# A change to a kernel

A Trainium2 kernel in raw Bass. Each change is traced through the code before it is run; then its result is given, and at the end why.

## The inputs

From the reference program:

~~~python
D_MODEL = 1024
BATCH = 1
SEQ = 512
DEPTH = 1
DEC_BATCH = 1
DEC_SEQ = 1024
PAST_LEN = 128
A_WIDTH = D_MODEL
A_GROUPS = 8
A_GROUP_CH = A_WIDTH // A_GROUPS
CHUNK = 128
HEAD_DIM = 128
N_Q_HEADS = D_MODEL // HEAD_DIM
N_KV_HEADS = 2
WINDOW = 128
BLOCK = 128
ROPE_THETA = 10000.0
Q_W = N_Q_HEADS * HEAD_DIM
KV_W = N_KV_HEADS * HEAD_DIM
IN_W = 2 * A_WIDTH + Q_W + 2 * KV_W + 2 * D_MODEL
SPLITS = (A_WIDTH, 2 * A_WIDTH, 2 * A_WIDTH + Q_W, 2 * A_WIDTH + Q_W + KV_W,
          2 * A_WIDTH + Q_W + 2 * KV_W, 2 * A_WIDTH + Q_W + 2 * KV_W + D_MODEL)
N_GROUPS = 4
EXPERTS_PER_GROUP = 8
N_EXPERTS = N_GROUPS * EXPERTS_PER_GROUP
TOP_K = 2
D_EXPERT = 512
MOE_BLOCK = 128
EPS = 1e-6
NEG = -1e30
kernel_name = "hybrid_sgmlp_swa_hmoe_encoder"
_drawn_inputs = setup_inputs
def setup_inputs(seed: int = 0) -> dict:
    key = jax.random.key(seed)
    ks = jax.random.split(key, 24)
    f32 = jnp.float32
    L = DEPTH
    def nrm(k, shape, scale):
        return jax.random.normal(k, shape, f32) * scale
    def gain(k, shape):
        return 1.0 + 0.01 * jax.random.normal(k, shape, f32)
    return {
        "x_prompt": nrm(ks[0], (BATCH, SEQ, D_MODEL), 1.0),
        "x_sample": nrm(ks[1], (DEC_BATCH, DEC_SEQ, D_MODEL), 1.0),
        "norm_mix_g": gain(ks[2], (L, D_MODEL)),
        "w_in": nrm(ks[3], (L, D_MODEL, IN_W), D_MODEL ** -0.5),
        "norm_v_g": gain(ks[4], (L, A_WIDTH)),
        "w_spatial": nrm(ks[5], (L, A_GROUPS, CHUNK, CHUNK), CHUNK ** -0.5),
        "b_spatial": 1.0 + nrm(ks[6], (L, A_GROUPS, CHUNK), 0.02),
        "q_norm_g": gain(ks[7], (L, HEAD_DIM)),
        "k_norm_g": gain(ks[8], (L, HEAD_DIM)),
        "sink": nrm(ks[9], (L, N_Q_HEADS), 0.5),
        "w_proj_a": nrm(ks[10], (L, A_WIDTH, D_MODEL), A_WIDTH ** -0.5),
        "w_proj_b": nrm(ks[11], (L, Q_W, D_MODEL), Q_W ** -0.5),
        "w_out": nrm(ks[12], (L, D_MODEL, D_MODEL), D_MODEL ** -0.5),
        "norm_ffn_g": gain(ks[13], (L, D_MODEL)),
        "w_router_group": nrm(ks[14], (L, D_MODEL, N_GROUPS), D_MODEL ** -0.5),
        "b_router_group": nrm(ks[15], (L, N_GROUPS), 0.01),
        "w_router_expert": nrm(ks[16], (L, D_MODEL, N_EXPERTS), D_MODEL ** -0.5),
        "b_router_expert": nrm(ks[17], (L, N_EXPERTS), 0.01),
        "w_gate_e": nrm(ks[18], (L, N_EXPERTS, D_MODEL, D_EXPERT), D_MODEL ** -0.5),
        "w_up_e": nrm(ks[19], (L, N_EXPERTS, D_MODEL, D_EXPERT), D_MODEL ** -0.5),
        "w_down_e": nrm(ks[20], (L, N_EXPERTS, D_EXPERT, D_MODEL), D_EXPERT ** -0.5),
    }
def setup_inputs(seed=0):
    import zlib
    import numpy as np
    out = dict(_drawn_inputs(seed))
    spreads = {}
    factors = {'norm_mix_g': 2.896,
     'norm_v_g': 4.546,
     'b_spatial': 3.83,
     'q_norm_g': 8.0,
     'k_norm_g': 8.0,
     'sink': 8.0,
     'norm_ffn_g': 2.959,
     'b_router_group': 26.302,
     'b_router_expert': 3.642}
    for name, (base, spread) in spreads.items():
        noise = np.random.default_rng([zlib.crc32(name.encode()), seed]).standard_normal(out[name].shape)
        drawn = base * np.exp(spread * noise) if base else spread * noise
        out[name] = __import__('jax').numpy.asarray(drawn.astype(out[name].dtype))
    for name, factor in factors.items():
        out[name] = (out[name] * factor).astype(out[name].dtype)
    return out
~~~

## The kernel

This version passes the check below. Parts that the changes do not touch are left out, as marked.

~~~python
from contextlib import ExitStack
import numpy as np
import concourse.bass as bass
from concourse import mybir
F32 = mybir.dt.float32
F32R = mybir.dt.float32r
I32 = mybir.dt.int32
ALU = mybir.AluOpType
ACT = mybir.ActivationFunctionType
AX_X = mybir.AxisListType.X
P = 128
D = 1024
KT = D // P
HD = 128
NH, NKV = 8, 2
REP = NH // NKV
S_PROMPT, S_SAMPLE = 512, 1024
T = S_PROMPT + S_SAMPLE
G = 512
NG = T // G
GT = G // P
NT = T // P
N_GROUPS, EPG = 4, 8
NE = N_GROUPS * EPG
DE = 512
CAP = T
MAXB = 2 * T // P + NE
NTAB = MAXB + 8
EPS = 1e-6
NEG = -1e30
BIG = 3e38
U0, V0, Q0, K0, VA0, GA0, GB0 = 0, 1024, 2048, 3072, 3328, 3584, 4608
PANELS = [("w_in", K0, 256), ("w_in", VA0, 256), ("w_in", Q0, 512), ("w_in", Q0 + 512, 512),
# ... lines 34 to 37 left out
PK, PVA, PQ, PGB, PPB, PV, PU, PGA, PPA, POUT = 0, 1, 2, 4, 6, 8, 10, 12, 14, 16
NP = len(PANELS)
NQ = 4
QPG = NP * NQ
NRAW = 3
NU = NH * GT
SCALE = float(HD) ** -0.5
def mixers(nc, a):
    with ExitStack() as ctx:
        base = nc.sbuf_base + (-nc.sbuf_base) % 64
        arena = {"at": base}
        def place(name, shape, dt, at=None):
            size = int(np.prod(shape[1:])) * 4
            if at is None:
                at = arena["at"]
                arena["at"] += size + (-size) % 32
            return nc.alloc_sbuf_tensor_at(name, shape, dt, offset=at)[...], at
# ... lines 55 to 109 left out
        main = [ctx.enter_context(nc.psum_tensor(f"main{i}", [P, 512], F32)) for i in range(4)]
        aux = [ctx.enter_context(nc.psum_tensor(f"aux{i}", [P, 512], F32)) for i in range(4)]
        def sem(name):
            return ctx.enter_context(nc.semaphore(name))
# ... lines 114 to 131 left out
        x2_done, y_out = sem("x2_done"), sem("y_out")
        pool_step, dve_step, settled = sem("pool_step"), sem("dve_step"), sem("settled")
        def quarter(i):
            p, q = divmod(i % QPG, NQ)
            name, c, n = PANELS[p]
            src = a[name][256 * q:256 * q + 256, c:c + n].rearrange("(k p) c -> p k c", p=P)
            buf = raw[i % NRAW][:, 0:2 * n].rearrange("p (k c) -> p k c", k=2)
            return src, buf, w_hi[p % 2][:, 2 * q:2 * q + 2, 0:n], w_lo[p % 2][:, 2 * q:2 * q + 2, 0:n]
        with nc.Block() as block:
            @block.sync
            def _(sp):
                sp.dma_start(ident, a["ident"]).then_inc(const_in, 16)
                sp.dma_start(g_mix, a["norm_mix_g"]).then_inc(const_in, 16)
                for i in range(NRAW):
                    src, buf, _, _ = quarter(i)
                    sp.dma_start(buf, src).then_inc(raw_in[i], 16)
                sp.dma_start(g_v, a["norm_v_g"]).then_inc(const_in, 16)
                for dst, name, n in ((gq, "q_norm_g", HD), (gk, "k_norm_g", HD), (sink, "sink", NH)):
                    sp.dma_start(dst, a[name].to_broadcast([P, n])).then_inc(const_in, 16)
                with sp.Fori(0, NG) as g:
                    for i in range(QPG):
                        sp.wait_ge(w_split, g * QPG + (i + 1))
                        src, buf, _, _ = quarter(i + NRAW)
                        sp.dma_start(buf, src).then_inc(raw_in[(i + NRAW) % NRAW], 16)
                sp.wait_ge(w_split, NG * QPG + 1)
                src, buf, _, _ = quarter(NRAW)
                sp.dma_start(buf, src).then_inc(raw_in[0], 16)
            @block.tensor
            def _(pe):
# ... lines 161 to 167 left out
                def take(b, g, reader, per, n):
                    if last[b] is not None:
                        sem_, per_, n_ = last[b]
                        pe.wait_ge(sem_, g * per_ + n_)
                    last[b] = (reader, per, n)
                    return aux[b]
                def transpose_h(g, k, ahead):
                    bank = take(k % 4, g, hT_done, KT, ahead * KT + k + 1)
                    for t in range(GT):
                        mm = pe.transpose(bank[:, t * P:(t + 1) * P], xn[:, t, k * P:(k + 1) * P], ident)
                    mm.then_inc(hT_ps, 1)
                def transpose_halo(g, ahead):
                    for b in range(2):
                        bank = take(b, g, hx_done, 2, 2 * ahead + b + 1)
                        for k in range(4):
                            c = (4 * b + k) * P
                            mm = pe.transpose(bank[:, k * P:(k + 1) * P], xh[:, c:c + P], ident)
                        mm.then_inc(hx_ps, 1)
# ... lines 186 to 197 left out
                def token_major(bank, stat_hi, stat_lo, p, side=None):
                    n = PANELS[p][2]
                    hi, lo = w_hi[p % 2], w_lo[p % 2]
                    for k in range(KT):
                        pe.matmul(bank[:, 0:n], stat_hi(k), hi[:, k, 0:n], start=(k == 0), stop=False)
                        pe.matmul(bank[:, 0:n], stat_hi(k), lo[:, k, 0:n], start=False, stop=False)
                        mm = pe.matmul(bank[:, 0:n], stat_lo(k), hi[:, k, 0:n], start=False, stop=(k == KT - 1))
                    return mm
# ... lines 206 to 214 left out
                def kT_tile(g, t):
                    pe.wait_ge(head_roped, g * 13 + (t + 1))
                    bank = take(2 + t % 2, g, kT_done, 5, t + 1)
                    for h in range(NKV):
                        mm = pe.transpose(bank[:, h * P:(h + 1) * P], kn[:, t, h * P:(h + 1) * P], ident)
                    mm.then_inc(kT_ps, 1)
                def qT_tile(g, i):
                    pe.wait_ge(head_roped, g * 13 + (5 + i + 1))
                    bank = take(2 + i % 2, g, qT_done, 8, i + 1)
                    for h in range(4):
                        mm = pe.transpose(bank[:, h * P:(h + 1) * P], qn[:, i // GT, i % GT, h * P:(h + 1) * P], ident)
                    mm.then_inc(qT_ps, 1)
# ... lines 227 to 254 left out
                def spatial(g, c):
                    bank = take(c % 4, g, mixed_ready, KT, c + 1)
                    for n in range(GT):
                        mm = pe.matmul(bank[:, n * P:(n + 1) * P], vn[:, n, c * P:(c + 1) * P], wsT[:, c, :],
                                       start=True, stop=True)
                    mm.then_inc(sp_ps, 1)
                first = list(last)
                with pe.Fori(0, NG) as g:
                    for p in range(NP):
# ... lines 264 to 297 left out
                                def side(i, p=p, j=j):
                                    attend(g, 16 * (p - PGB) + 4 * j + i)
# ... lines 300 to 315 left out
                        if p in (PK, PVA):
                            if p == PK:
                                pe.wait_ge(hx_done, g * 2 + 2)
                            bank = take(p, g, *((head_normed, 13, 5) if p == PK else (va_done, 5, 5)))
                            token_major(bank, lambda k: hx_hi[:, k, :], lambda k: hx_lo[:, k, :], p).then_inc(halo_ready, 1)
                        if p == PVA:
                            kT_tile(g, 4)
# ... lines 323 to 385 left out
                def copy_kT(g, t):
                    act.wait_ge(kT_ps, g * 5 + (t + 1))
                    b = 2 + t % 2
                    act.activation(kT[:, :, (t + 1) * P:(t + 2) * P], aux[b][:, 0:2 * P].rearrange("p (h q) -> p h q", h=2),
                                   ACT.Copy).then_inc(kT_done, 1)
                def copy_qT(g, i):
                    act.wait_ge(qT_ps, g * 8 + (i + 1))
                    b, q, t = 2 + i % 2, i // GT, i % GT
                    act.activation(qT[:, 4 * q:4 * q + 4, t * P:(t + 1) * P], aux[b][:].rearrange("p (h q) -> p h q", h=4),
                                   ACT.Copy).then_inc(qT_done, 1)
                def round_a(g, c):
                    act.wait_ge(a_ready, g * KT + (c + 1))
                    act.activation(aT_hi[:, c, :], tmp[c % 2], ACT.Copy).then_inc(a_hi_done, 1)
                def round_m(g, c):
                    act.wait_ge(m_ready, g * KT + (c + 1))
                    act.activation(m_hi[:, c, :], tmp[c % 2], ACT.Copy).then_inc(m_hi_done, 1)
# ... lines 402 to 472 left out
            def _(dve):
                def split_lo(g, i):
                    _, buf, hi, lo = quarter(i)
                    dve.wait_ge(w_hi_done, g * QPG + (i + 1))
                    dve.tensor_tensor(lo, buf, hi.bitcast(F32), ALU.subtract).then_inc(w_split, 1)
                def prep(n, k):
                    if k < 0:
                        dve.wait_ge(rsx_ready, n + 1)
                        for t in range(GT):
                            dve.tensor_scalar(xn[:, t, :], xn[:, t, :], rsx[:, t:t + 1], None, ALU.mult).then_inc(xn_ready, 1)
                        dve.tensor_scalar(xh, xh, rsx[:, 4:5], None, ALU.mult).then_inc(xn_ready, 1)
                    elif k < KT:
                        dve.wait_ge(hT_hi_done, n * KT + (k + 1))
# ... lines 486 to 503 left out
                for k in range(-1, KT + 2):
                    prep(0, k)
                def head_norm(g, i, bank, n, dst):
                    h = n // HD
                    dve.wait_ge(sq_ready, g * 13 + (i + 1))
                    dve.reduce_sum(ssq[:, 0:h], sq[:, 0:n].rearrange("p (h d) -> p h d", h=h), AX_X).then_inc(ssq_ready, 1)
                    dve.wait_ge(rsq_ready, g * 13 + (i + 1))
                    dve.tensor_tensor(dst, bank[:, 0:n].rearrange("p (h d) -> p h d", h=h),
                                      rsq[:, 0:h].unsqueeze(2).to_broadcast([P, h, HD]), ALU.mult).then_inc(head_normed, 1)
# ... lines 513 to 552 left out
                def a_lo(g, c):
                    dve.wait_ge(a_hi_done, g * KT + (c + 1))
                    dve.tensor_tensor(aT_lo[:, c, :], tmp[c % 2], aT_hi[:, c, :].bitcast(F32),
                                      ALU.subtract).then_inc(a_done, 1)
                with dve.Fori(0, NG) as g:
                    for p in range(NP):
# ... lines 559 to 561 left out
                        if p == PU:
                            dve.wait_ge(rsv_ready, g + 1)
                            for t in range(GT):
                                dve.tensor_scalar(vn[:, t, :], vn[:, t, :], rsv[:, t:t + 1], None, ALU.mult).then_inc(vn_ready, 1)
                        for j in range(4):
                            split_lo(g, NQ * (p + 1) + j)
# ... lines 568 to 615 left out
            def _(pool):
                def settle():
                    pool.sem_inc(settled, 1)
                def rms(out, ss, n, width, link):
                    settle()
                    pool.tensor_scalar(out, ss, 1.0 / width, EPS, ALU.mult, ALU.add).then_inc(pool_step, 1)
                    pool.wait_ge(pool_step, link())
                    return pool.tensor_tensor(out, out, half[:, 0:n], ALU.pow)
                counted = {"n": 0, "per": 0}
                def link_at(g, base):
                    def link():
                        counted["n"] += 1
                        return g * PER_BODY + (base + counted["n"])
                    return link
                PREP_STEPS = 1
                PER_BODY = 13 * 4 + 2 + 1
                def load_group(n, row, halo):
                    pool.dma_start(xn, a["x_all"][bass.ds(row, G), :].rearrange("(t p) d -> p t d", p=P)).then_inc(x_in, 16)
                    pool.dma_start(xh, a["x_all"][bass.ds(halo, P), :]).then_inc(xh_in, 16)
                    pool.dma_start(rope, a["rope"][bass.ds(n * P, P), :].rearrange("p (t c f) -> p t c f", t=5, c=2)).then_inc(table_in, 16)
                    pool.dma_start(mask, a["mask"][bass.ds(n * P, P), :].rearrange("p (m k) -> p m k", m=3)).then_inc(table_in, 16)
                pool.dma_start(ws, a["w_spatial"].rearrange("g p q -> p g q")).then_inc(ws_in, 16)
                pool.memset(half, -0.5).then_inc(const_set, 1)
# ... lines 639 to 644 left out
                with pool.Fori(0, NG) as g:
                    link = link_at(g, PREP_STEPS)
                    def rope_heads(i, t, n, gain, dst):
                        h = n // HD
                        pool.wait_ge(ssq_ready, g * 13 + (i + 1))
# ... lines 650 to 668 left out
                    def weigh(s):
                        if 0 <= s < NU:
                            pool.wait_ge(rden_ready, g * NU + (s + 1))
                            settle()
                            pool.tensor_scalar(pr[s % 3], pr[s % 3], stat[:, s % 4, 5:6], 1.0, ALU.mult,
                                               ALU.mult).then_inc(p_ready, 1)
# ... lines 675 to 712 left out
                    settle()
                    pool.dma_start(x2, a["x_all"][bass.ds(g * G, G), :].rearrange("(t p) d -> p t d", p=P)).then_inc(x2_in, 16)
                    load_group(g + 1, g * G + G, g * G + 2 * G)
                    pool.wait_ge(ssx_ready, g * 5 + 10)
                    rms(rsx[:, 0:5], ssx[:, 0:5], 5, D, link).then_inc(rsx_ready, 1)
                    for t in range(GT):
                        pool.wait_ge(x2_done, g * 8 + (8 + 4 + t + 1))
                        settle()
                        for dst in (a["y"], a["x2s"]):
                            pool.dma_start(dst[bass.ds(g * G + t * P, P), :], x2[:, t, :]).then_inc(y_out, 16)
                    pool.wait_ge(y_out, g * 2 * GT * 16 + 2 * GT * 16)
                assert counted["n"] == PER_BODY, counted
def route(nc, a):
    with ExitStack() as ctx:
        def sb(name, shape, dt=F32):
            return ctx.enter_context(nc.sbuf_tensor(name, shape, dt))[...]
        def sem(name):
            return ctx.enter_context(nc.semaphore(name))
# ... lines 731 to 752 left out
        A = [sb(f"r_A{k}", [P, NT, NE]) for k in range(2)]
# ... lines 754 to 761 left out
        bi = sb("r_bi", [1, NTAB])
        cmp_, cmpe = sb("r_cmp", [1, NTAB, NE]), sb("r_cmpe", [1, NTAB, NE])
        be, bs, bb = sb("r_be", [1, NTAB]), sb("r_bs", [1, NTAB]), sb("r_bb", [1, NTAB])
        tab = sb("r_tab", [1, 3, NTAB], I32)
        bank = [ctx.enter_context(nc.psum_tensor(f"r_ps{i}", [P, 512], F32)) for i in range(8)]
        const_in, x_in, zero_set, set_done, ids_done, pads_out, slots_set = (
            sem("r_const_in"), [sem(f"r_x_in{i}") for i in range(NG)], sem("r_zero_set"), sem("r_set_done"),
# ... lines 769 to 773 left out
        step, pstep, ent_ready, tab_ready, list_out, tab_out = (
            sem("r_step"), sem("r_pstep"), sem("r_ent_ready"), sem("r_tab_ready"), sem("r_list_out"), sem("r_tab_out"))
        with nc.Block() as block:
            @block.sync
            def _(sp):
                for dst, name in ((ident, "ident"), (g_ffn, "norm_ffn_g"), (upper, "upper")):
                    sp.dma_start(dst, a[name]).then_inc(const_in, 16)
                sp.dma_start(w_r[:, :, 0:N_GROUPS], a["w_router_group"].rearrange("(k p) c -> p k c", p=P)).then_inc(const_in, 16)
                sp.dma_start(w_r[:, :, N_GROUPS:], a["w_router_expert"].rearrange("(k p) c -> p k c", p=P)).then_inc(const_in, 16)
                sp.dma_start(bias[:, 0:N_GROUPS], a["b_router_group"].to_broadcast([P, N_GROUPS])).then_inc(const_in, 16)
                sp.dma_start(bias[:, N_GROUPS:], a["b_router_expert"].to_broadcast([P, NE])).then_inc(const_in, 16)
                sp.dma_start(cst, a["counts"].to_broadcast([P, 2 * (EPG + NE)]).rearrange("p (a b) -> p a b", a=2)).then_inc(const_in, 16)
                sp.dma_start(bi, a["blocks"]).then_inc(const_in, 16)
                for r in range(NG):
                    sp.dma_start(x[:, r * GT:(r + 1) * GT, :],
                                 a["x2s"][r * G:(r + 1) * G, :].rearrange("(t p) d -> p t d", p=P)).then_inc(x_in[r], 16)
                sp.wait_ge(zero_set, 1)
                for dst in (a["y"], a["x2s"]):
                    sp.dma_start(dst[T:T + P, :], zero).then_inc(pads_out, 16)
                sp.wait_ge(tab_ready, 1)
                sp.dma_start(a["table"], tab).then_inc(tab_out, 16)
                sp.wait_ge(tab_out, 16)
                sp.wait_ge(pads_out, 32)
            @block.tensor
            def _(pe):
                pe.wait_ge(const_in, 9 * 16)
                def transposes(r, k):
                    pe.wait_ge(x_in[r], 16)
                    n = r * KT + k
                    if n >= 4:
                        pe.wait_ge(t_done, n - 3)
                    for t in range(GT):
                        mm = pe.transpose(bank[n % 4][:, t * P:(t + 1) * P], x[:, r * GT + t, k * P:(k + 1) * P], ident)
                    mm.then_inc(t_ps, 1)
                def products(r):
                    pe.wait_ge(t_done, (r + 1) * KT)
                    for t in range(GT):
                        for k in range(KT):
                            mm = pe.matmul(bank[4 + r][:, 64 * t:64 * t + N_GROUPS + NE], h2T[:, r % 2, k, t * P:(t + 1) * P],
                                           w_r[:, k, :], start=(k == 0), stop=(k == KT - 1))
                    mm.then_inc(l_ps, 1)
                for r in range(NG):
                    for k in range(KT):
                        transposes(r, k)
                    products(r)
                pe.wait_ge(A_ready, 1)
                pe.wait_ge(set_done, 1)
                flat = Asum.rearrange("p t e -> p (t e)")
                pe.matmul(bank[0][:, 0:NT * NE], upper, flat, start=True, stop=True)
                pe.matmul(bank[1][:, 0:NT * NE], ones, flat, start=True, stop=True).then_inc(rank_ps, 1)
            @block.scalar
            def _(act):
                act.wait_ge(const_in, 9 * 16)
                for r in range(NG):
                    act.wait_ge(x_in[r], 16)
                    for k in range(KT):
                        n = r * KT + k
                        act.wait_ge(t_ps, n + 1)
                        if r == 2 and k == 0:
                            act.wait_ge(l_ps, 1)
                        act.activation(h2T[:, r % 2, k, :], bank[n % 4][:], ACT.Copy, scale=g_ffn[:, k:k + 1]).then_inc(t_done, 1)
                        if k % 2:
                            t = r * GT + k // 2
                            if t:
                                act.wait_ge(sq_done, t)
                            act.activation(junk, x[:, t, :], ACT.Square, accum_out=ss[:, t:t + 1]).then_inc(sq_done, 1)
                act.wait_ge(gsub_ready, 1)
                act.activation(eg, s4, ACT.Exp).then_inc(eg_done, 1)
                act.wait_ge(dif_ready, 1)
                act.activation(ratio, dif, ACT.Exp).then_inc(ratio_done, 1)
            @block.vector
            def _(dve):
                n = [0]
                def link(ins):
                    n[0] += 1
                    ins.then_inc(step, 1)
                    dve.wait_ge(step, n[0])
                def over(ap, n_):
                    return ap.unsqueeze(2).to_broadcast([P, NT, n_])
                def across(ap):
                    return ap.unsqueeze(1).to_broadcast([P, NT, ap.shape[-1]])
                dve.memset(zero, 0.0).then_inc(zero_set, 1)
# ... lines 856 to 868 left out
                def first_max(vals, width, top, scratch, onehot):
                    link(dve.tensor_reduce(top, vals, AX_X, ALU.max))
                    link(dve.tensor_tensor(scratch, vals, over(top, width), ALU.is_equal))
                    link(dve.scalar_tensor_tensor(out=scratch, in0=scratch, scalar=-100.0, in1=across(cst[:, 0, 0:width]),
                                                  op0=ALU.mult, op1=ALU.add))
                    link(dve.tensor_reduce(pick, scratch, AX_X, ALU.min))
                    link(dve.tensor_tensor(onehot, across(cst[:, 1, 0:width]), over(pick, width), ALU.is_equal))
# ... lines 876 to 919 left out
                link(dve.tensor_reduce(bs, cmpe, AX_X, ALU.max))
                link(dve.tensor_scalar(be, be, float(NE - 1), None, ALU.min))
                link(dve.tensor_tensor(bb, bi, bs, ALU.subtract))
                link(dve.tensor_scalar(bb, bb, float(P), None, ALU.mult))
                link(dve.scalar_tensor_tensor(out=bb, in0=be, scalar=float(CAP), in1=bb, op0=ALU.mult, op1=ALU.add))
                link(dve.tensor_scalar(bb, bb, float(NE * CAP - P), None, ALU.min))
                dve.tensor_copy(tab[:, 0, :], be)
                dve.tensor_copy(tab[:, 1, :], bb)
                link(dve.tensor_copy(tab[:, 2, :], pend[:, NE - 1:NE].to_broadcast([1, NTAB])))
                dve.sem_inc(tab_ready, 1)
            @block.gpsimd
            def _(pool):
                pool.memset(half, -0.5)
                pool.iota(pad[:, :, 0].bitcast(I32), pattern=[[0, CAP * NE // P // P], [1, P]], base=T, channel_multiplier=0)
                pool.memset(pad[:, :, 1], 0.0)
                pool.iota(ids, pattern=[[P, NT]], base=0, channel_multiplier=1).then_inc(ids_done, 1)
                pool.wait_ge(ids_done, 1)
                pool.dma_start(a["slots"].rearrange("(p c) two -> p c two", p=P), pad).then_inc(slots_set, 16)
                pool.wait_ge(sq_done, NT)
                pool.tensor_scalar(rs, ss, 1.0 / D, EPS, ALU.mult, ALU.add).then_inc(pstep, 1)
                pool.wait_ge(pstep, 1)
                pool.tensor_tensor(rs, rs, half, ALU.pow).then_inc(rs_done, 1)
                pool.wait_ge(ent_ready, 1)
                pool.wait_ge(slots_set, 16)
                for k in range(2):
                    for t in range(NT):
                        pool.indirect_dma_start(a["slots"], bass.IndirectOffsetOnAxis(ap=dest[:, k, t:t + 1], axis=0),
                                                ent[:, k, t, :], None).then_inc(list_out, 16)
                pool.wait_ge(list_out, 2 * NT * 16)
def experts(nc, a):
    with ExitStack() as ctx:
        def sb(name, shape, dt=F32):
            return ctx.enter_context(nc.sbuf_tensor(name, shape, dt))[...]
        def sem(name):
            return ctx.enter_context(nc.semaphore(name))
        wg, wu, wd = sb("e_wg", [P, KT, DE]), sb("e_wu", [P, KT, DE]), sb("e_wd", [P, DE // P, D])
        tab = sb("e_tab", [1, 3, NTAB], I32)
        ident, g_ffn, half = sb("e_ident", [P, P]), sb("e_g", [P, KT]), sb("e_half", [P, 1])
        nxt, cur, prv = sb("e_nxt", [P, 2]), sb("e_cur", [P, 2]), sb("e_prv", [P, 2])
        xg, junk = sb("e_xg", [P, D]), sb("e_junk", [P, D])
        ss, ms, rs, hrs, hrs2 = (sb(f"e_{n}", [P, 1]) for n in ("ss", "ms", "rs", "hrs", "hrs2"))
        xT = sb("e_xT", [P, KT, P])
        th, hid, hidT = sb("e_th", [P, DE]), sb("e_hid", [P, DE]), sb("e_hidT", [P, DE // P, P])
        yo = sb("e_yo", [P, D])
        ps_g, ps_u, ps_h = (ctx.enter_context(nc.psum_tensor(f"e_ps{n}", [P, 512], F32)) for n in "guh")
        ps_x = [ctx.enter_context(nc.psum_tensor(f"e_psx{i}", [P, 512], F32)) for i in range(2)]
        ps_y = [ctx.enter_context(nc.psum_tensor(f"e_psy{i}", [P, 512], F32)) for i in range(2)]
        tab_in, const_in, set_done = sem("e_tab_in"), sem("e_const_in"), sem("e_set_done")
        wg_in, wu_in, wd_in = sem("e_wg_in"), sem("e_wu_in"), sem("e_wd_in")
        slots_in, x_in, y_out = sem("e_slots_in"), sem("e_x_in"), sem("e_y_out")
        g_ps, u_ps, x_ps, y_ps, h_ps = sem("e_g_ps"), sem("e_u_ps"), sem("e_x_ps"), sem("e_y_ps"), sem("e_h_ps")
        xT_done, tanh_done, glu_done, hid_done, hidT_done, yo_done = (
            sem("e_xT_done"), sem("e_tanh_done"), sem("e_glu_done"), sem("e_hid_done"), sem("e_hidT_done"), sem("e_yo_done"))
        ss_done, rs_done, shifted, pstep, settled = (
            sem("e_ss_done"), sem("e_rs_done"), sem("e_shifted"), sem("e_pstep"), sem("e_settled"))
        with nc.Block() as block:
            def blocks(eng):
                eng.wait_ge(tab_in, 16)
                return eng.value_load(tab[0:1, 2, 0:1], min_val=2 * T // P, max_val=MAXB)
            @block.sync
            def _(sp):
                sp.dma_start(tab, a["table"]).then_inc(tab_in, 16)
                sp.dma_start(ident, a["ident"]).then_inc(const_in, 16)
                sp.dma_start(g_ffn, a["norm_ffn_g"]).then_inc(const_in, 16)
                n = blocks(sp)
                def expert(i):
                    return sp.value_load(tab[0:1, 0, bass.ds(i, 1)], min_val=0, max_val=NE - 1)
                def load_gate(e):
                    sp.dma_start(wg, a["w_gate_e"][bass.ds(e, 1), :, :].rearrange("o (k p) c -> p (o k) c", p=P)).then_inc(wg_in, 16)
                def load_up(e):
                    sp.dma_start(wu, a["w_up_e"][bass.ds(e, 1), :, :].rearrange("o (k p) c -> p (o k) c", p=P)).then_inc(wu_in, 16)
                def load_down(e):
                    sp.dma_start(wd, a["w_down_e"][bass.ds(e, 1), :, :].rearrange("o (k p) c -> p (o k) c", p=P)).then_inc(wd_in, 16)
                e = expert(0)
                load_gate(e)
                load_up(e)
                load_down(e)
                with sp.Fori(1, n) as i:
                    e = expert(i)
                    sp.wait_ge(g_ps, i)
                    sp.sem_inc(settled, 1)
                    load_gate(e)
                    sp.wait_ge(u_ps, i)
                    sp.sem_inc(settled, 1)
                    load_up(e)
                    sp.wait_ge(y_ps, i)
                    sp.sem_inc(settled, 1)
                    load_down(e)
            @block.tensor
            def _(pe):
                n = blocks(pe)
                pe.wait_ge(const_in, 32)
                def turn_x(i):
                    pe.wait_ge(x_in, (i + 1) * 16)
                    for b in range(2):
                        for k in range(4):
                            c = (4 * b + k) * P
                            mm = pe.transpose(ps_x[b][:, k * P:(k + 1) * P], xg[:, c:c + P], ident)
                        mm.then_inc(x_ps, 1)
                def gate_up(i):
                    pe.wait_ge(xT_done, i * 2 + 2)
                    for w, ps, w_in, done in ((wg, ps_g, wg_in, g_ps), (wu, ps_u, wu_in, u_ps)):
                        pe.wait_ge(w_in, (i + 1) * 16)
                        for k in range(KT):
                            mm = pe.matmul(ps[:], xT[:, k, :], w[:, k, :], start=(k == 0), stop=(k == KT - 1))
                        mm.then_inc(done, 1)
                def down(i):
                    pe.wait_ge(wd_in, (i + 1) * 16)
                    pe.wait_ge(hidT_done, i + 1)
                    for h in range(2):
                        for k in range(DE // P):
                            mm = pe.matmul(ps_y[h][:], hidT[:, k, :], wd[:, k, h * 512:(h + 1) * 512], start=(k == 0),
                                           stop=(k == DE // P - 1))
                    mm.then_inc(y_ps, 1)
                def turn_hidden(i):
                    pe.wait_ge(hid_done, i + 1)
                    for k in range(DE // P):
                        mm = pe.transpose(ps_h[:, k * P:(k + 1) * P], hid[:, k * P:(k + 1) * P], ident)
                    mm.then_inc(h_ps, 1)
                turn_x(0)
                gate_up(0)
                turn_x(1)
                turn_hidden(0)
                with pe.Fori(1, n) as i:
                    gate_up(i)
                    turn_x(i + 1)
                    pe.wait_ge(yo_done, i * 2)
                    down(i - 1)
                    turn_hidden(i)
                pe.wait_ge(yo_done, n * 2)
                down(n - 1)
            @block.scalar
            def _(act):
                n = blocks(act)
                def squares(i):
                    act.wait_ge(x_in, (i + 1) * 16)
                    act.activation(junk, xg, ACT.Square, accum_out=ss).then_inc(ss_done, 1)
                def tanh(i):
                    act.wait_ge(g_ps, i + 1)
                    act.wait_ge(rs_done, i + 1)
                    act.activation(th, ps_g[:], ACT.Tanh, scale=hrs).then_inc(tanh_done, 1)
                def hidden(i):
                    act.wait_ge(h_ps, i + 1)
                    act.activation(hidT, ps_h[:].rearrange("p (k q) -> p k q", k=DE // P), ACT.Copy).then_inc(hidT_done, 1)
                squares(0)
                tanh(0)
                act.wait_ge(ss_done, 1)
                squares(1)
                hidden(0)
                with act.Fori(1, n) as i:
                    tanh(i)
                    act.wait_ge(ss_done, i + 1)
                    squares(i + 1)
                    act.wait_ge(y_ps, i)
                    hidden(i)
            @block.vector
            def _(dve):
                n = blocks(dve)
                dve.wait_ge(const_in, 32)
                dve.sem_inc(yo_done, 2)
                def copy_x(i):
                    for b in range(2):
                        dve.wait_ge(x_ps, i * 2 + (b + 1))
                        dve.tensor_tensor(xT[:, 4 * b:4 * b + 4, :], ps_x[b][:].rearrange("p (k q) -> p k q", k=4),
                                          g_ffn[:, 4 * b:4 * b + 4].unsqueeze(2).to_broadcast([P, 4, P]),
                                          ALU.mult).then_inc(xT_done, 1)
                def glu(i):
                    dve.wait_ge(tanh_done, i + 1)
                    dve.scalar_tensor_tensor(out=th, in0=th, scalar=1.0, in1=ps_g[:], op0=ALU.add, op1=ALU.mult).then_inc(glu_done, 1)
                    dve.wait_ge(glu_done, i + 1)
                    dve.wait_ge(u_ps, i + 1)
                    dve.scalar_tensor_tensor(out=hid, in0=th, scalar=hrs2, in1=ps_u[:], op0=ALU.mult, op1=ALU.mult).then_inc(hid_done, 1)
                def weigh(i):
                    dve.wait_ge(y_ps, i + 1)
                    dve.wait_ge(shifted, i + 1)
                    for h in range(2):
                        dve.tensor_scalar(yo[:, h * 512:(h + 1) * 512], ps_y[h][:], prv[:, 1:2], None, ALU.mult).then_inc(yo_done, 1)
                copy_x(0)
                glu(0)
                copy_x(1)
                with dve.Fori(1, n) as i:
                    glu(i)
                    copy_x(i + 1)
                    weigh(i - 1)
                weigh(n - 1)
            @block.gpsimd
            def _(pool):
                pool.memset(half, -0.5).then_inc(set_done, 1)
                n = blocks(pool)
                pool.wait_ge(set_done, 1)
                def fetch(i):
                    first = pool.value_load(tab[0:1, 1, bass.ds(i, 1)], min_val=0, max_val=NE * CAP - P)
                    pool.dma_start(nxt, a["slots"][bass.ds(first, P), :]).then_inc(slots_in, 16)
                    pool.wait_ge(slots_in, (i + 1) * 16)
                    pool.sem_inc(settled, 1)
                    pool.indirect_dma_start(xg, None, a["x2s"], bass.IndirectOffsetOnAxis(ap=nxt[:, 0:1].bitcast(I32), axis=0)).then_inc(x_in, 16)
                def root(i, link):
                    pool.wait_ge(ss_done, i + 1)
                    pool.sem_inc(settled, 1)
                    pool.tensor_scalar(ms, ss, 1.0 / D, EPS, ALU.mult, ALU.add).then_inc(pstep, 1)
                    pool.wait_ge(pstep, link(1))
                    pool.tensor_tensor(rs, ms, half, ALU.pow).then_inc(pstep, 1)
                    pool.wait_ge(pstep, link(2))
                    pool.sem_inc(settled, 1)
                    pool.tensor_scalar(hrs, rs, 0.5, 1.0, ALU.mult, ALU.mult).then_inc(pstep, 1)
                    pool.wait_ge(pstep, link(3))
                    pool.tensor_tensor(hrs2, hrs, rs, ALU.mult).then_inc(rs_done, 1)
                def scatter():
                    pool.indirect_dma_start(a["y"], bass.IndirectOffsetOnAxis(ap=prv[:, 0:1].bitcast(I32), axis=0), yo, None,
                                            compute_op=ALU.add).then_inc(y_out, 16)
                fetch(0)
                root(0, lambda k: k)
                pool.wait_ge(x_ps, 2)
                pool.wait_ge(x_in, 16)
                pool.tensor_copy(cur, nxt).then_inc(pstep, 1)
                pool.wait_ge(pstep, 4)
                fetch(1)
                pool.wait_ge(hid_done, 1)
                root(1, lambda k: 4 + k)
                with pool.Fori(1, n) as i:
                    pool.wait_ge(x_ps, i * 2 + 2)
                    pool.wait_ge(x_in, i * 16 + 16)
                    pool.sem_inc(settled, 1)
                    pool.tensor_copy(prv, cur).then_inc(shifted, 1)
                    pool.wait_ge(shifted, i)
                    pool.sem_inc(settled, 1)
                    pool.tensor_copy(cur, nxt).then_inc(pstep, 1)
                    pool.wait_ge(pstep, i * 4 + 4)
                    fetch(i + 1)
                    pool.wait_ge(hid_done, i + 1)
                    root(i + 1, lambda k: i * 4 + (4 + k))
                    pool.wait_ge(yo_done, i * 2 + 2)
                    pool.sem_inc(settled, 1)
                    scatter()
                    pool.wait_ge(y_out, i * 16)
                pool.sem_inc(settled, 1)
                pool.tensor_copy(prv, cur).then_inc(shifted, 1)
                pool.wait_ge(yo_done, n * 2 + 2)
                pool.sem_inc(settled, 1)
                scatter()
                pool.wait_ge(y_out, n * 16)
_WEIGHTS = ["norm_mix_g", "w_in", "norm_v_g", "w_spatial", "b_spatial", "q_norm_g", "k_norm_g", "sink", "w_proj_a",
            "w_proj_b", "w_out", "norm_ffn_g", "w_router_group", "b_router_group", "w_router_expert",
            "b_router_expert", "w_gate_e", "w_up_e", "w_down_e"]
# ... lines 1164 to 1186 left out
def kernel(x_prompt, x_sample, **weights):
# ... lines 1188 to 1201 left out
    for name in arrays:
        arrays[name] = np.ascontiguousarray(arrays[name])
        a[name] = nc.dram_tensor(name, arrays[name].shape, mybir.dt.from_np(arrays[name].dtype), kind="ExternalInput").ap()
    a["y"] = nc.dram_tensor("y", (T + P, D), F32, kind="ExternalOutput").ap()
    a["x2s"] = nc.dram_tensor("x2s", (T + P, D), F32, kind="Internal").ap()
    a["slots"] = nc.dram_tensor("slots", (NE * CAP, 2), F32, kind="Internal").ap()
    a["table"] = nc.dram_tensor("table", (1, 3, NTAB), I32, kind="Internal").ap()
    build(nc, a)
    y = run_bass_kernel_spmd(nc, [arrays], core_ids=[0]).results[0]["y"]
    return y[None, :S_PROMPT], y[None, S_PROMPT:T]
def build(nc, a):
    mixers(nc, a)
    route(nc, a)
    experts(nc, a)
~~~

## The check

Each version is built for the chip and then run in the instruction-level simulator with its race detector on. The run must end, and the outputs must be finite and agree with the reference within bounds. A version can fail by a data race, a semaphore race, a deadlock, NaN or inf, wrong values, a read of memory that it has not written, or a refusal by the build. The simulator fills memory that was never written with NaN and refuses most reads of bytes that still belong to an earlier tile. The race detector takes semaphore waits and drains, with what follows from them, as order. Queue order serves between TensorE's matmuls and transposes, except in the row-tile case below; on another engine it does not order a compute instruction's write after an earlier compute instruction's read, whatever the distance. It also counts as data races, when nothing orders them, two engines on one PSUM bank and 32-partition quadrant, reads included; two matmuls from different row tiles of one tiling mode into one bank and quadrant; and two Pool instructions in which different Q7 cores both read or both write the same 16 partitions, the cores being counted from each operand's start partition. A wait on an engine's compute instruction covers its earlier compute instructions. Most reads of SBUF or PSUM bytes last written under another tensor's name are refused, padding included.

## Change 1, to the kernel above

~~~diff
--- before.py
+++ after.py
@@ -762,7 +762,8 @@
         bi = sb("r_bi", [1, NTAB])
         cmp_, cmpe = sb("r_cmp", [1, NTAB, NE]), sb("r_cmpe", [1, NTAB, NE])
         be, bs, bb = sb("r_be", [1, NTAB]), sb("r_bs", [1, NTAB]), sb("r_bb", [1, NTAB])
-        tab = sb("r_tab", [1, 3, NTAB], I32)
+        new = sb("r_new", [1, NTAB])
+        tab = sb("r_tab", [1, 4, NTAB], I32)
         bank = [ctx.enter_context(nc.psum_tensor(f"r_ps{i}", [P, 512], F32)) for i in range(8)]
         const_in, x_in, zero_set, set_done, ids_done, pads_out, slots_set = (
             sem("r_const_in"), [sem(f"r_x_in{i}") for i in range(NG)], sem("r_zero_set"), sem("r_set_done"),
@@ -920,11 +921,13 @@
                 link(dve.tensor_reduce(bs, cmpe, AX_X, ALU.max))
                 link(dve.tensor_scalar(be, be, float(NE - 1), None, ALU.min))
                 link(dve.tensor_tensor(bb, bi, bs, ALU.subtract))
+                link(dve.tensor_tensor(new, bi, bs, ALU.is_equal))
                 link(dve.tensor_scalar(bb, bb, float(P), None, ALU.mult))
                 link(dve.scalar_tensor_tensor(out=bb, in0=be, scalar=float(CAP), in1=bb, op0=ALU.mult, op1=ALU.add))
                 link(dve.tensor_scalar(bb, bb, float(NE * CAP - P), None, ALU.min))
                 dve.tensor_copy(tab[:, 0, :], be)
                 dve.tensor_copy(tab[:, 1, :], bb)
+                dve.tensor_copy(tab[:, 3, :], new)
                 link(dve.tensor_copy(tab[:, 2, :], pend[:, NE - 1:NE].to_broadcast([1, NTAB])))
                 dve.sem_inc(tab_ready, 1)
             @block.gpsimd
@@ -953,9 +956,10 @@
         def sem(name):
             return ctx.enter_context(nc.semaphore(name))
         wg, wu, wd = sb("e_wg", [P, KT, DE]), sb("e_wu", [P, KT, DE]), sb("e_wd", [P, DE // P, D])
-        tab = sb("e_tab", [1, 3, NTAB], I32)
+        tab = sb("e_tab", [1, 4, NTAB], I32)
         ident, g_ffn, half = sb("e_ident", [P, P]), sb("e_g", [P, KT]), sb("e_half", [P, 1])
-        nxt, cur, prv = sb("e_nxt", [P, 2]), sb("e_cur", [P, 2]), sb("e_prv", [P, 2])
+        ring = sb("e_ring", [P, 4, 2])
+        nxt, prv = sb("e_nxt", [P, 2]), sb("e_prv", [P, 2])
         xg, junk = sb("e_xg", [P, D]), sb("e_junk", [P, D])
         ss, ms, rs, hrs, hrs2 = (sb(f"e_{n}", [P, 1]) for n in ("ss", "ms", "rs", "hrs", "hrs2"))
         xT = sb("e_xT", [P, KT, P])
@@ -965,7 +969,7 @@
         ps_x = [ctx.enter_context(nc.psum_tensor(f"e_psx{i}", [P, 512], F32)) for i in range(2)]
         ps_y = [ctx.enter_context(nc.psum_tensor(f"e_psy{i}", [P, 512], F32)) for i in range(2)]
         tab_in, const_in, set_done = sem("e_tab_in"), sem("e_const_in"), sem("e_set_done")
-        wg_in, wu_in, wd_in = sem("e_wg_in"), sem("e_wu_in"), sem("e_wd_in")
+        wg_in, wu_in, wd_in = ([sem(f"e_{n}_in{h}") for h in range(2)] for n in ("wg", "wu", "wd"))
         slots_in, x_in, y_out = sem("e_slots_in"), sem("e_x_in"), sem("e_y_out")
         g_ps, u_ps, x_ps, y_ps, h_ps = sem("e_g_ps"), sem("e_u_ps"), sem("e_x_ps"), sem("e_y_ps"), sem("e_h_ps")
         xT_done, tanh_done, glu_done, hid_done, hidT_done, yo_done = (
@@ -978,33 +982,34 @@
                 return eng.value_load(tab[0:1, 2, 0:1], min_val=2 * T // P, max_val=MAXB)
             @block.sync
             def _(sp):
+                reads = {"w_gate_e": g_ps, "w_up_e": u_ps, "w_down_e": y_ps}
                 sp.dma_start(tab, a["table"]).then_inc(tab_in, 16)
                 sp.dma_start(ident, a["ident"]).then_inc(const_in, 16)
                 sp.dma_start(g_ffn, a["norm_ffn_g"]).then_inc(const_in, 16)
                 n = blocks(sp)
-                def expert(i):
-                    return sp.value_load(tab[0:1, 0, bass.ds(i, 1)], min_val=0, max_val=NE - 1)
-                def load_gate(e):
-                    sp.dma_start(wg, a["w_gate_e"][bass.ds(e, 1), :, :].rearrange("o (k p) c -> p (o k) c", p=P)).then_inc(wg_in, 16)
-                def load_up(e):
-                    sp.dma_start(wu, a["w_up_e"][bass.ds(e, 1), :, :].rearrange("o (k p) c -> p (o k) c", p=P)).then_inc(wu_in, 16)
-                def load_down(e):
-                    sp.dma_start(wd, a["w_down_e"][bass.ds(e, 1), :, :].rearrange("o (k p) c -> p (o k) c", p=P)).then_inc(wd_in, 16)
-                e = expert(0)
-                load_gate(e)
-                load_up(e)
-                load_down(e)
-                with sp.Fori(1, n) as i:
-                    e = expert(i)
-                    sp.wait_ge(g_ps, i)
-                    sp.sem_inc(settled, 1)
-                    load_gate(e)
-                    sp.wait_ge(u_ps, i)
-                    sp.sem_inc(settled, 1)
-                    load_up(e)
-                    sp.wait_ge(y_ps, i)
-                    sp.sem_inc(settled, 1)
-                    load_down(e)
+                def load(i, dst, name, w_in):
+                    e = sp.value_load(tab[0:1, 0, bass.ds(i, 1)], min_val=0, max_val=NE - 1)
+                    new = sp.value_load(tab[0:1, 3, bass.ds(i, 1)], min_val=0, max_val=1)
+                    k = dst.shape[1] // 2
+                    for h in range(2):
+                        if not isinstance(i, int):
+                            sp.wait_ge(reads[name], i * 2 + (h + (1 if name == "w_down_e" else -1)))
+                            sp.sem_inc(settled, 1)
+                        elif i:
+                            sp.wait_ge(reads[name], i * 2 + h - 1)
+                        src = a[name][bass.ds(e, 1), h * k * P:(h + 1) * k * P, :].rearrange("o (k p) c -> p (o k) c", p=P)
+                        sp.dma_start(dst[:, h * k:(h + 1) * k, :], src, cond=None if isinstance(i, int) and not i else new,
+                                     bounds_check=None).then_inc(w_in[h], 16)
+                load(0, wg, "w_gate_e", wg_in)
+                load(0, wu, "w_up_e", wu_in)
+                load(0, wd, "w_down_e", wd_in)
+                load(1, wg, "w_gate_e", wg_in)
+                load(1, wu, "w_up_e", wu_in)
+                with sp.Fori(1, n - 1) as i:
+                    load(i + 1, wg, "w_gate_e", wg_in)
+                    load(i + 1, wu, "w_up_e", wu_in)
+                    load(i, wd, "w_down_e", wd_in)
+                load(n - 1, wd, "w_down_e", wd_in)
             @block.tensor
             def _(pe):
                 n = blocks(pe)
@@ -1019,23 +1024,28 @@
                 def gate_up(i):
                     pe.wait_ge(xT_done, i * 2 + 2)
                     for w, ps, w_in, done in ((wg, ps_g, wg_in, g_ps), (wu, ps_u, wu_in, u_ps)):
-                        pe.wait_ge(w_in, (i + 1) * 16)
                         for k in range(KT):
+                            if k % 4 == 0:
+                                pe.wait_ge(w_in[k // 4], (i + 1) * 16)
                             mm = pe.matmul(ps[:], xT[:, k, :], w[:, k, :], start=(k == 0), stop=(k == KT - 1))
-                        mm.then_inc(done, 1)
+                            if k % 4 == 3:
+                                mm.then_inc(done, 1)
                 def down(i):
-                    pe.wait_ge(wd_in, (i + 1) * 16)
                     pe.wait_ge(hidT_done, i + 1)
-                    for h in range(2):
-                        for k in range(DE // P):
+                    for k in range(DE // P):
+                        if k % 2 == 0:
+                            pe.wait_ge(wd_in[k // 2], (i + 1) * 16)
+                        for h in range(2):
                             mm = pe.matmul(ps_y[h][:], hidT[:, k, :], wd[:, k, h * 512:(h + 1) * 512], start=(k == 0),
                                            stop=(k == DE // P - 1))
-                    mm.then_inc(y_ps, 1)
+                        if k % 2:
+                            mm.then_inc(y_ps, 1)
                 def turn_hidden(i):
                     pe.wait_ge(hid_done, i + 1)
                     for k in range(DE // P):
                         mm = pe.transpose(ps_h[:, k * P:(k + 1) * P], hid[:, k * P:(k + 1) * P], ident)
                     mm.then_inc(h_ps, 1)
+                pe.sem_inc(y_ps, 2)
                 turn_x(0)
                 gate_up(0)
                 turn_x(1)
@@ -1055,7 +1065,7 @@
                     act.wait_ge(x_in, (i + 1) * 16)
                     act.activation(junk, xg, ACT.Square, accum_out=ss).then_inc(ss_done, 1)
                 def tanh(i):
-                    act.wait_ge(g_ps, i + 1)
+                    act.wait_ge(g_ps, i * 2 + 2)
                     act.wait_ge(rs_done, i + 1)
                     act.activation(th, ps_g[:], ACT.Tanh, scale=hrs).then_inc(tanh_done, 1)
                 def hidden(i):
@@ -1070,7 +1080,7 @@
                     tanh(i)
                     act.wait_ge(ss_done, i + 1)
                     squares(i + 1)
-                    act.wait_ge(y_ps, i)
+                    act.wait_ge(y_ps, i * 2 + 2)
                     hidden(i)
             @block.vector
             def _(dve):
@@ -1087,10 +1097,10 @@
                     dve.wait_ge(tanh_done, i + 1)
                     dve.scalar_tensor_tensor(out=th, in0=th, scalar=1.0, in1=ps_g[:], op0=ALU.add, op1=ALU.mult).then_inc(glu_done, 1)
                     dve.wait_ge(glu_done, i + 1)
-                    dve.wait_ge(u_ps, i + 1)
+                    dve.wait_ge(u_ps, i * 2 + 2)
                     dve.scalar_tensor_tensor(out=hid, in0=th, scalar=hrs2, in1=ps_u[:], op0=ALU.mult, op1=ALU.mult).then_inc(hid_done, 1)
                 def weigh(i):
-                    dve.wait_ge(y_ps, i + 1)
+                    dve.wait_ge(y_ps, i * 2 + 4)
                     dve.wait_ge(shifted, i + 1)
                     for h in range(2):
                         dve.tensor_scalar(yo[:, h * 512:(h + 1) * 512], ps_y[h][:], prv[:, 1:2], None, ALU.mult).then_inc(yo_done, 1)
@@ -1107,10 +1117,17 @@
                 pool.memset(half, -0.5).then_inc(set_done, 1)
                 n = blocks(pool)
                 pool.wait_ge(set_done, 1)
-                def fetch(i):
+                def load_slots(i):
                     first = pool.value_load(tab[0:1, 1, bass.ds(i, 1)], min_val=0, max_val=NE * CAP - P)
-                    pool.dma_start(nxt, a["slots"][bass.ds(first, P), :]).then_inc(slots_in, 16)
-                    pool.wait_ge(slots_in, (i + 1) * 16)
+                    pool.dma_start(ring[:, i % 4, :] if isinstance(i, int) else ring[:, bass.ds(i % 4, 1), :],
+                                   a["slots"][bass.ds(first, P), :]).then_inc(slots_in, 16)
+                def entry(i):
+                    return ring[:, i % 4, :] if isinstance(i, int) else ring[:, bass.ds(i % 4, 1), :].rearrange("p o c -> p (o c)")
+                def gather(i, copied):
+                    pool.wait_ge(slots_in, i * 16 + 16)
+                    pool.sem_inc(settled, 1)
+                    pool.tensor_copy(nxt, entry(i)).then_inc(pstep, 1)
+                    pool.wait_ge(pstep, copied)
                     pool.sem_inc(settled, 1)
                     pool.indirect_dma_start(xg, None, a["x2s"], bass.IndirectOffsetOnAxis(ap=nxt[:, 0:1].bitcast(I32), axis=0)).then_inc(x_in, 16)
                 def root(i, link):
@@ -1127,37 +1144,42 @@
                 def scatter():
                     pool.indirect_dma_start(a["y"], bass.IndirectOffsetOnAxis(ap=prv[:, 0:1].bitcast(I32), axis=0), yo, None,
                                             compute_op=ALU.add).then_inc(y_out, 16)
-                fetch(0)
-                root(0, lambda k: k)
+                load_slots(0)
+                pool.iota(prv[:, 0:1].bitcast(I32), pattern=[[0, 1]], base=T, channel_multiplier=1)
+                pool.memset(yo, 0.0).then_inc(pstep, 1)
+                pool.wait_ge(pstep, 1)
+                scatter()
+                gather(0, 2)
+                load_slots(1)
+                root(0, lambda k: 2 + k)
                 pool.wait_ge(x_ps, 2)
                 pool.wait_ge(x_in, 16)
-                pool.tensor_copy(cur, nxt).then_inc(pstep, 1)
-                pool.wait_ge(pstep, 4)
-                fetch(1)
+                gather(1, 6)
+                load_slots(2)
                 pool.wait_ge(hid_done, 1)
-                root(1, lambda k: 4 + k)
+                root(1, lambda k: 6 + k)
                 with pool.Fori(1, n) as i:
                     pool.wait_ge(x_ps, i * 2 + 2)
                     pool.wait_ge(x_in, i * 16 + 16)
+                    gather(i + 1, i * 5 + 5)
+                    load_slots(i + 2)
+                    pool.wait_ge(y_out, i * 16)
                     pool.sem_inc(settled, 1)
-                    pool.tensor_copy(prv, cur).then_inc(shifted, 1)
+                    pool.tensor_copy(prv, entry(i + 3)).then_inc(shifted, 1)
+                    pool.wait_ge(hid_done, i + 1)
+                    root(i + 1, lambda k: i * 5 + (5 + k))
                     pool.wait_ge(shifted, i)
-                    pool.sem_inc(settled, 1)
-                    pool.tensor_copy(cur, nxt).then_inc(pstep, 1)
-                    pool.wait_ge(pstep, i * 4 + 4)
-                    fetch(i + 1)
-                    pool.wait_ge(hid_done, i + 1)
-                    root(i + 1, lambda k: i * 4 + (4 + k))
                     pool.wait_ge(yo_done, i * 2 + 2)
                     pool.sem_inc(settled, 1)
                     scatter()
-                    pool.wait_ge(y_out, i * 16)
+                pool.wait_ge(y_out, n * 16)
                 pool.sem_inc(settled, 1)
-                pool.tensor_copy(prv, cur).then_inc(shifted, 1)
+                pool.tensor_copy(prv, entry(n + 3)).then_inc(shifted, 1)
+                pool.wait_ge(shifted, n)
                 pool.wait_ge(yo_done, n * 2 + 2)
                 pool.sem_inc(settled, 1)
                 scatter()
-                pool.wait_ge(y_out, n * 16)
+                pool.wait_ge(y_out, n * 16 + 16)
 _WEIGHTS = ["norm_mix_g", "w_in", "norm_v_g", "w_spatial", "b_spatial", "q_norm_g", "k_norm_g", "sink", "w_proj_a",
             "w_proj_b", "w_out", "norm_ffn_g", "w_router_group", "b_router_group", "w_router_expert",
             "b_router_expert", "w_gate_e", "w_up_e", "w_down_e"]
@@ -1205,7 +1227,7 @@
     a["y"] = nc.dram_tensor("y", (T + P, D), F32, kind="ExternalOutput").ap()
     a["x2s"] = nc.dram_tensor("x2s", (T + P, D), F32, kind="Internal").ap()
     a["slots"] = nc.dram_tensor("slots", (NE * CAP, 2), F32, kind="Internal").ap()
-    a["table"] = nc.dram_tensor("table", (1, 3, NTAB), I32, kind="Internal").ap()
+    a["table"] = nc.dram_tensor("table", (1, 4, NTAB), I32, kind="Internal").ap()
     build(nc, a)
     y = run_bass_kernel_spmd(nc, [arrays], core_ids=[0]).results[0]["y"]
     return y[None, :S_PROMPT], y[None, S_PROMPT:T]
~~~

### Trace

1. The diff, hunk by hunk.
 - route: adds `new` `[1, NTAB]`; `tab` grows to 4 rows.
 - route, vector: adds `is_equal` into `new` and a copy into `tab[:, 3, :]`.
 - experts, buffers: `tab` gets 4 rows; `ring` `[P, 4, 2]` replaces `cur`.
 - experts, semaphores: `wg_in`, `wu_in`, `wd_in` become pairs.
 - sync: one `load(i, dst, name, w_in)` in halves, conditional on `new`; gate and up run one block ahead.
 - tensor: half-wise waits and increments on `g_ps`, `u_ps`, `y_ps`; `down` is reordered k-outer; `y_ps` is seeded with 2.
 - scalar and vector: waits rescaled.
 - gpsimd: `fetch` becomes `load_slots`, `entry` and `gather`; a zero scatter to the pad rows is added; `pstep` and `y_out` counts change; the loop's `shifted` wait moves and one for n is added after the loop.
 - kernel: DRAM `table` has 4 rows.

2. Route table. `link(dve.tensor_tensor(new, bi, bs, ALU.is_equal))` follows linked writes of `bs`. The old `link(dve.tensor_tensor(bb, bi, bs, ALU.subtract))` with `be*CAP` treats `bs` as the first block of the expert, so equality marks a new expert and gives 0 or 1. How `bs` is compared is in left-out lines. The copy into row 3 precedes the linked row-2 copy, whose wait covers it before `tab_ready`. DRAM, `r_tab` and `e_tab` all have 4 rows, so shapes agree.

3. Gate and up loads: is a half overwritten while still being read? `gate_up(j)` brings `g_ps` to 2j+1 and 2j+2. `load(1, wg)` waits 1 and 2. In the loop, `load(i + 1, wg)` waits (i+1)*2+h-1: for i=1, 3 and 4, the halves of `gate_up(1)`; for i=n-2, 2n-3 and 2n-2, the halves of `gate_up(n-2)`. Each matches the half being replaced. One transfer per semaphore is in flight, since the matmul behind the wait consumed the earlier count. Whether a skipped `cond` DMA still posts its 16 is builder behaviour that the printed lines do not show.

4. Down loads. `pe.sem_inc(y_ps, 2)` starts at 2; `down(j)` reaches 2j+3 and 2j+4. `load(i, wd)` waits 2i+1 and 2i+2, the halves of `down(i-1)`: 3 and 4 for i=1, and 2n-1 and 2n for the trailing `load(n - 1, ...)`. `wd` half 0 is k=0,1, matching `h * k * P` with k=2. The two `ps_y` groups interleave in different banks, so neither `start` clears the other's bits; the Trainium skill's page "PSUM — Partial Sum Buffer" limits a zero region to one bank.

5. Consumers. `tanh(i)` waits `g_ps` 2i+2, the end of `gate_up(i)`. `glu(i)` waits `u_ps` 2i+2. `hidden(i)` waits `y_ps` 2i+2, the end of `down(i-1)`, so `hidT` is free. `weigh(i)` waits 2i+4, the end of `down(i)`. All are consistent.

6. Ring slots. `load_slots(i + 2)` writes slot (i+2)%4, the slot of block i-2. That block was last read by the `prv` copy in iteration i-1, and `pool.wait_ge(shifted, i)` there covers it. At i=2, slot 0 is rewritten after `shifted` 1. `entry(i + 3)` is block i-1's slot. The final copy reads (n-1)%4 while the unawaited last load writes (n+1)%4. These are different bytes. `slots_in`: `gather(2)` waits 48, exactly loads 0, 1 and 2, with no later load issued.

7. First scatter. `iota` fills `prv[:, 0:1]` with T+p; `memset(yo)` raises `pstep` to 1, and that wait covers both. It adds zero to the pad rows, which route zeroed and awaited. Could DVE overwrite `yo` while this DMA reads it? `weigh(0)` waits `shifted` 1, whose copy follows `pool.wait_ge(y_out, i * 16)` with 16 at i=1. That orders it. The loop later waits i*16 for the initial scatter plus i-1 more, and the end waits n*16 and then n*16+16. Those counts match.

8. `pstep` in the prologue. `memset` gives 1. `gather(0, 2)` adds one: 2. `root` increments `pstep` three times (`ms`, `rs`, `hrs`); its fourth instruction raises `rs_done`. So `root(0, 2 + k)` gives 3, 4, 5. `gather(1, 6)` gives 6. `root(1, 6 + k)` gives 7, 8, 9. Every constant agrees.

9. `pstep` in the loop. At i=1, `gather(i + 1, i * 5 + 5)` brings it to 10 and waits 10. `root(2)` with `i * 5 + (5 + k)` waits 11, 12, 13 and reaches each. The `prv` copy raises `shifted`, not `pstep`, and the scatter raises `y_out`. The iteration ends at 13.

10. Does a fifth increment per trip exist? At i=2, `gather(3, 15)` issues `pool.tensor_copy(nxt, entry(i)).then_inc(pstep, 1)`, which makes 14, then `pool.wait_ge(pstep, copied)` asks for 15. A trip has one increment from `gather` and three from `root`, four in all; the constants step by five. `pstep` belongs to the experts' Pool stream alone, and every printed increment of it sits there. The next would be `root`'s, behind this very wait. The value stays at 14.

11. Is i=2 reached? `blocks` has `min_val=2 * T // P`, 24, so the loop runs i=1 to at least 23. Trip i=1 must first finish: `gather(2)` feeds `turn_x(2)`; `hid_done` 2 comes from `glu(1)`, which needs `rs_done` 2 from `root(1)` and the weights of block 1; `yo_done` 4 comes from `weigh(0)` after `shifted` 1 and `down(0)`. All are available. Trip 2's entry waits, `x_ps` 6 and `x_in` 48, come from `turn_x(2)` and `gather(2)`.

12. Consequences. `gather(3)` never issues its indirect DMA, so `x_in` stops at 48. `turn_x(3)` on the PE and `squares(3)` on ScalarE wait for 64 and never proceed. DVE waits in `copy_x(3)`, and sync waits for later `g_ps` or `y_ps` values.

13. Weighing. No unordered access was found in the weight halves, the ring, `prv` or `yo`. The builder's treatment of `cond`, the modulo slice and the `[P, 1, 2]` DMA destination remains a small refusal risk. The `pstep` shortfall occurs on every schedule at the second loop trip and stops Pool before wrong values could be compared. The forecast is a deadlock.

Verdict before the run: it deadlocks (chance of passing: 3 in 100).

### Result

The version deadlocked.

~~~text
DeadlockException: Deadlock detected!
simulate(): machine quiescent with 24 timeline(s) still parked — deadlock:
  core 0 I-7132: parked on SemWait { wait: SyncWait { sync_type: semaphore, id: 215, ant_name: Some("e_y_ps"), wait_mode: sem_ge_reg, wait_value: None, wait_reg: Some("SP_tmp_7129") }, receive_overhead_ns: 0 }
  core 0 I-7322: parked on SemWait { wait: SyncWait { sync_type: semaphore, id: 210, ant_name: Some("e_x_in"), wait_mode: sem_ge_reg, wait_value: None, wait_reg: Some("PE_tmp_7319") }, receive_overhead_ns: 29 }
  core 0 I-7409: parked on SemWait { wait: SyncWait { sync_type: semaphore, id: 210, ant_name: Some("e_x_in"), wait_mode: sem_ge_reg, wait_value: None, wait_reg: Some("Activation_tmp_7406") }, receive_overhead_ns: 8 }
[cut]
~~~

## Why change 1 failed

Another version passed the same check. Against the failing version:

~~~diff
--- before.py
+++ after.py
@@ -993,7 +993,7 @@
                     k = dst.shape[1] // 2
                     for h in range(2):
                         if not isinstance(i, int):
-                            sp.wait_ge(reads[name], i * 2 + (h + (1 if name == "w_down_e" else -1)))
+                            sp.wait_ge(reads[name], i * 2 + (h + (3 if name == "w_down_e" else -1)))
                             sp.sem_inc(settled, 1)
                         elif i:
                             sp.wait_ge(reads[name], i * 2 + h - 1)
@@ -1045,7 +1045,7 @@
                     for k in range(DE // P):
                         mm = pe.transpose(ps_h[:, k * P:(k + 1) * P], hid[:, k * P:(k + 1) * P], ident)
                     mm.then_inc(h_ps, 1)
-                pe.sem_inc(y_ps, 2)
+                pe.sem_inc(y_ps, 4)
                 turn_x(0)
                 gate_up(0)
                 turn_x(1)
@@ -1080,7 +1080,7 @@
                     tanh(i)
                     act.wait_ge(ss_done, i + 1)
                     squares(i + 1)
-                    act.wait_ge(y_ps, i * 2 + 2)
+                    act.wait_ge(y_ps, i * 2 + 4)
                     hidden(i)
             @block.vector
             def _(dve):
@@ -1100,7 +1100,7 @@
                     dve.wait_ge(u_ps, i * 2 + 2)
                     dve.scalar_tensor_tensor(out=hid, in0=th, scalar=hrs2, in1=ps_u[:], op0=ALU.mult, op1=ALU.mult).then_inc(hid_done, 1)
                 def weigh(i):
-                    dve.wait_ge(y_ps, i * 2 + 4)
+                    dve.wait_ge(y_ps, i * 2 + 6)
                     dve.wait_ge(shifted, i + 1)
                     for h in range(2):
                         dve.tensor_scalar(yo[:, h * 512:(h + 1) * 512], ps_y[h][:], prv[:, 1:2], None, ALU.mult).then_inc(yo_done, 1)
@@ -1161,13 +1161,13 @@
                 with pool.Fori(1, n) as i:
                     pool.wait_ge(x_ps, i * 2 + 2)
                     pool.wait_ge(x_in, i * 16 + 16)
-                    gather(i + 1, i * 5 + 5)
+                    gather(i + 1, i * 4 + 6)
                     load_slots(i + 2)
                     pool.wait_ge(y_out, i * 16)
                     pool.sem_inc(settled, 1)
                     pool.tensor_copy(prv, entry(i + 3)).then_inc(shifted, 1)
                     pool.wait_ge(hid_done, i + 1)
-                    root(i + 1, lambda k: i * 5 + (5 + k))
+                    root(i + 1, lambda k: i * 4 + (6 + k))
                     pool.wait_ge(shifted, i)
                     pool.wait_ge(yo_done, i * 2 + 2)
                     pool.sem_inc(settled, 1)
~~~

The deadlock comes from Pool's `pstep` count. In the prologue, `memset` makes 1, `gather(0, 2)` makes 2, `root(0, ...)` makes 3 to 5, `gather(1, 6)` makes 6 and `root(1, ...)` makes 7 to 9. Each loop trip adds four: one copy in `gather` and three `then_inc(pstep, 1)` in `root`, whose last instruction raises `rs_done`.

`gather(i + 1, i * 5 + 5)` fits i=1 (10), and that trip ends at 13. At i=2 the copy makes 14 while `pool.wait_ge(pstep, copied)` asks for 15. The only later increments sit behind that wait.

The gather of block 3 is never issued, so `x_in` stays at 48. PE in `turn_x(3)` and ScalarE in `squares(3)` need 64, which are likely the two `e_x_in` lines. PE stops before `down(1)`, so `y_ps` stays at 4 while sync's `load(2, wd)` needs 5, likely the `e_y_ps` line. The printed part names no Pool wait.

The repair's `i * 4 + 6` and `i * 4 + (6 + k)` give 10 to 13, then 14 to 17. That is a real cure. The `y_ps` edits raise the seed and every wait by 2 and cancel.

The deciding rule is code arithmetic: no remaining instruction can meet the wait. A chip would hang too (not run).

The trace in hindsight. The cause was found. Step 10 decided it: 14 reached against 15 asked, after step 9's correct 13. 

Step 12's cascade fits the message: PE and ScalarE are parked on `e_x_in`, and sync on `e_y_ps`. Step 12 left sync's semaphore open between `g_ps` and `y_ps`; the message settles it as `y_ps`.

Step 2 rested partly on left-out lines for `bs`. Step 3 left the count posted by a skipped `cond` DMA open, and step 13 the modulo slice and the ring's DMA shape. The failing version built, so refusal is excluded, and the other version passed with all of these unchanged, which settles them for this check.

To carry over. When a loop's waits on a cumulative semaphore are rewritten, count the increments one trip really makes and compare them with the multiplier of `i`; test the second trip, since the first can match by its offset alone.
